# A change to a kernel

A Trainium2 kernel in raw Bass. Each change is traced through the code before it is run; then its result is given, and at the end why.

## The inputs

From the reference program:

~~~python
D_MODEL = 1024
BATCH = 1
SEQ = 512
DEPTH = 1
SB_HEADS = 8
SB_HEAD_DIM = 64
SB_WIDTH = SB_HEADS * SB_HEAD_DIM
SB_BLOCK = 128
GDN_HEADS = 4
GDN_HEAD_DIM = 128
GDN_WIDTH = GDN_HEADS * GDN_HEAD_DIM
GDN_CONV = 4
GDN_CHUNK = 64
D_MIX = SB_WIDTH + GDN_WIDTH
D_IN = 3 * SB_WIDTH + 4 * GDN_WIDTH + 2 * GDN_HEADS
PEER_HEADS = 8
PEER_NKEYS = 128
PEER_EXPERTS = PEER_NKEYS * PEER_NKEYS
PEER_DKEY = 256
PEER_HALF = PEER_DKEY // 2
PEER_TOPK = 16
PEER_TOKEN_BLOCK = 128
EPS = 1e-6
kernel_name = 'hybrid_stickbreak_gdn_peer'
_drawn_inputs = setup_inputs
def setup_inputs(seed: int = 0) -> dict:
    key = jax.random.key(seed)
    ks = jax.random.split(key, 17)
    f32 = jnp.float32
    L = DEPTH
    def nrm(k, shape, scale):
        return jax.random.normal(k, shape, f32) * scale
    def gain(k, shape):
        return 1.0 + 0.02 * jax.random.normal(k, shape, f32)
    dt = jnp.exp(jax.random.uniform(ks[8], (L, GDN_HEADS), f32, math.log(1e-3), math.log(1e-1)))
    return {
        'x': jax.random.normal(ks[0], (BATCH, SEQ, D_MODEL), f32),
        'norm1_g': gain(ks[1], (L, D_MODEL)),
        'w_in': nrm(ks[2], (L, D_MODEL, D_IN), D_MODEL ** -0.5),
        'sb_q_norm_g': gain(ks[3], (L, SB_HEAD_DIM)),
        'sb_k_norm_g': gain(ks[4], (L, SB_HEAD_DIM)),
        'sb_out_norm_g': gain(ks[5], (L, SB_HEAD_DIM)),
        'gdn_conv_w': nrm(ks[6], (L, GDN_CONV, 3 * GDN_WIDTH), GDN_CONV ** -0.5),
        'gdn_a_log': jnp.log(jax.random.uniform(ks[7], (L, GDN_HEADS), f32, 1.0, 16.0)),
        'gdn_dt_bias': dt + jnp.log(-jnp.expm1(-dt)),
        'gdn_out_norm_g': gain(ks[9], (L, GDN_HEAD_DIM)),
        'w_out': nrm(ks[10], (L, D_MIX, D_MODEL), D_MIX ** -0.5),
        'norm2_g': gain(ks[11], (L, D_MODEL)),
        'peer_w_q': nrm(ks[12], (L, D_MODEL, PEER_HEADS * PEER_DKEY), D_MODEL ** -0.5),
        'peer_keys1': nrm(ks[13], (L, PEER_HEADS, PEER_NKEYS, PEER_HALF), PEER_HALF ** -0.5),
        'peer_keys2': nrm(ks[14], (L, PEER_HEADS, PEER_NKEYS, PEER_HALF), PEER_HALF ** -0.5),
        'peer_u': nrm(ks[15], (L, PEER_EXPERTS, D_MODEL), D_MODEL ** -0.5),
        'peer_v': nrm(ks[16], (L, PEER_EXPERTS, D_MODEL), PEER_TOPK ** -0.5),
    }
def setup_inputs(seed=0):
    import zlib
    import numpy as np
    out = dict(_drawn_inputs(seed))
    spreads = {}
    factors = {'sb_q_norm_g': 5.552,
     'sb_k_norm_g': 6.448,
     'sb_out_norm_g': 3.399,
     'gdn_out_norm_g': 15.256,
     'norm2_g': 13.034}
    for name, (base, spread) in spreads.items():
        noise = np.random.default_rng([zlib.crc32(name.encode()), seed]).standard_normal(out[name].shape)
        drawn = base * np.exp(spread * noise) if base else spread * noise
        out[name] = __import__('jax').numpy.asarray(drawn.astype(out[name].dtype))
    for name, factor in factors.items():
        out[name] = (out[name] * factor).astype(out[name].dtype)
    return out
~~~

## The kernel

This version passes the check below. Parts that the changes do not touch are left out, as marked.

~~~python
import math
from contextlib import ExitStack
import concourse.bass as bass
from concourse import mybir
ALU = mybir.AluOpType
ACT = mybir.ActivationFunctionType
AX = mybir.AxisListType
F32 = mybir.dt.float32
I32 = mybir.dt.int32
U32 = mybir.dt.uint32
P = 128
D = 1024
T = 512
NT = T // P
DC = D // P
SBH, SBD = 8, 64
SBW = SBH * SBD
GH, GD = 4, 128
GW = GH * GD
CONV = 4
EPS = 1e-6
COL_GQ, COL_Z = 3 * SBW, 3 * SBW + 3 * GW
COL_AB = COL_Z + GW
PH, NKEYS, HALF, TOPK = 8, 128, 128, 16
KEY_BITS = 7
NS = 2 * PH
SEL = PH * TOPK
NEG = -1.0e30
LOWEST = -3.0e38
NL = 7
KB = 256
GT = 2
NG = NT // GT
TG = GT * P
BLOCK_COL = {"gq": COL_GQ, "gk": COL_GQ + GW, "gv": COL_GQ + 2 * GW, "z": COL_Z,
             "sq": 0, "sk": SBW, "sv": 2 * SBW}
CHANNELS = ("gq", "gk", "gv")
BLOCKS = [["gk", "gq", "gv", "z", "sk", "sq", "sv"], ["sk", "sq", "sv", "gk", "gq", "gv", "z"]]
WCOLS = 256
NBLK = 2 * len(BLOCKS[0])
NUNIT = 2 * NBLK
WRING = [3, 2]
AT_ONCE = [4, 2, 1, 1]
def step_heads(t, i):
    n = AT_ONCE[t]
    return [i % 2 + 2 * (hh + n * (i // 2)) for hh in range(n)]
UH = 2
UK = UH * TOPK
NQ = P // UK
LAG = UK + 4
UNITS = NT * PH // UH
ZG, ZW = 36, 32
CHOOSE_AT, CHOOSE_EVERY = SEL - 20, 14
LINKS = 13
def link_places():
    at = {}
    first = {(i, h): (i - 1) * SEL + CHOOSE_AT + CHOOSE_EVERY * h for i in range(1, NT) for h in range(PH)}
    first.update({(0, h): 24 + CHOOSE_EVERY * (h - 3) for h in range(3, PH)})
    first[0, 2] = 9
    for choice, n in first.items():
        for link in range(LINKS):
            at.setdefault(n + link, []).append(choice + (link,))
    for link in range(LINKS):
        at.setdefault(1 + link // 2, []).append((0, 1, link))
    return at
LINK_AT = link_places()
CHOICES = [(0, 0)] + sorted({choice[:2] for links in LINK_AT.values() for choice in links})
SOFT_BEFORE = 8
WEIGH_BEFORE, WEIGH_AFTER = [UK - 4, UK - 3, UK - 2], [1, 2, 3]
SOFT = {UK * (k + 1) - SOFT_BEFORE: k for k in range(UNITS)}
def spread(main, extra):
    out, j = [], 0
    for i, m in enumerate(main):
        out.append(m)
        want = len(extra) * (i + 1) // len(main)
        out += extra[j:want]
        j = want
    return out
def unit(g, u):
    b, k = divmod(u, 2)
    return BLOCKS[g][b // 2], b % 2, k
def unit_of(g, name, part, k):
    return 4 * BLOCKS[g].index(name) + 2 * part + k
def inverse(t):
    return [("bc", t, 0), ("kk", t, 0)] + [(kind, t, lv) for lv in range(NL) for kind in ("x", "y")]
def recur(t):
    return [("nw", t, 0), ("vn", t, 0), ("os", t, 0), ("st", t, 0), ("on", t, 0)]
def stick(tiles, ahead):
    steps = [(t, i) for t in tiles for i in range(SBH // AT_ONCE[t])]
    out = []
    for k in range(len(steps) + ahead + 1):
        for kind, behind in (("z", 0), ("r", ahead), ("o", ahead + 1), ("sp", 1)):
            if 0 <= k - behind < len(steps):
                out.append((kind,) + steps[k - behind])
    return out
STICKS = [step[1:] for tiles in ([0, 1], [2, 3]) for step in stick(tiles, 2) if step[0] == "z"]
def route(t):
    return [("h2T", t, 0), ("h2T", t, 1), ("q", t, 0), ("q", t, 1), ("s", t, 0), ("q", t, 2), ("s", t, 1),
            ("q", t, 3), ("s", t, 2), ("s", t, 3)]
def first_group():
    after = {0: [("ga", 0, 0)], 1: [("silu", 0, 0), ("ga", 0, 1)], 4: [("silu", 0, 3), ("sqr", 0, 0)],
             5: [("ss", 0, 0), ("silu", 0, 4), ("ga", 0, 2)], 8: [("silu", 0, 7), ("sqr", 0, 1)],
             9: [("ss", 0, 1), ("silu", 0, 8)],
             10: [("silu", 0, 9), ("qk", 0, 0), ("qk", 1, 0)], 13: [("mv", 0, 0)], 14: [("mv", 1, 0), ("mk", 0, 0)],
             15: [("mk", 1, 0)], 18: [("sn", 0, 1)], 19: [("sn", 1, 1)], 20: [("sback", 0, 1)],
             21: [("sback", 1, 1)], 22: [("sn", 0, 0)], 23: [("sn", 1, 0)], 24: [("sback", 0, 0)], 25: [("sback", 1, 0)]}
# ... lines 107 to 125 left out
HELD = {("st", 1, 0): 1, ("add", 1, 0): 8, ("add", 1, 1): 8, ("n2", 1, 0): 8}
LAST_QUERIES = {26: ("q", 0, 3), 27: ("s", 0, 3), 28: ("q", 1, 2), 29: ("s", 1, 2), 30: ("q", 1, 3), 31: ("s", 1, 3)}
# ... lines 128 to 144 left out
SCALE_AT, BEGIN = 32, 40
DELTA = 143
LEVELS = DELTA + 8
RECUR = LEVELS + 4 * NL
MIXED = RECUR + 20
END = MIXED + 14
# ... lines 151 to 206 left out
def layer_kernel(nc, x, norm1_g, w_in, w_ab, sb_q_norm_g, sb_k_norm_g, sb_out_norm_g, gdn_conv_w, gdn_a_log,
                 gdn_dt_bias, gdn_out_norm_g, w_out, norm2_g, peer_w_q, keys_t, peer_u, peer_v, out):
    x_d = x[0].rearrange("(t p) d -> p t d", p=P)
    out_d = out[0].rearrange("(t p) d -> p t d", p=P)
# ... lines 211 to 213 left out
    BEFORE, AT = first_group(), places()
    ORDER = BEFORE + [step for n in sorted(AT) for step in AT[n]]
# ... lines 216 to 222 left out
    BEFORE_USES = {b: max(n for step, (bb, n) in USE.items() if bb == b) for b in (4, 5, 6, 7)}
    UNITS_DONE = [step for step in ORDER if step[0] == "proj" and unit(step[1], step[2])[0] in CHANNELS]
    NORMED = [step for step in ORDER if step[0] == "sn"]
    with ExitStack() as ctx:
        def sb(name, shape, dt=F32):
            return ctx.enter_context(nc.sbuf_tensor(name, shape, dt))
        def sem(name):
            return ctx.enter_context(nc.semaphore(name))
        arena = sb("arena", [P, 211 * KB])
        def at(kb, *shape):
            n = math.prod(shape)
            o = int(kb * KB)
            v = arena[:, o:o + n]
            if len(shape) == 2:
                v = v.rearrange("p (a b) -> p a b", a=shape[0])
            elif len(shape) == 3:
                v = v.rearrange("p (a b c) -> p a b c", a=shape[0], b=shape[1])
            return v
        xs = at(0, NT, D)
        S = at(189, GH, P)
# ... lines 243 to 245 left out
        swap = at(202.5, P)
# ... lines 247 to 271 left out
        def of_tiles(i0, i1, i2, i3):
            return [at(k, GH, P) for k in (i0, i1, i2, i3)]
# ... lines 274 to 285 left out
        UB, VB = 8, 10
        TAIL = NT * SEL - UK
        v_row = [at(16 + 4 * i if i < 8 else 203 + 4 * (i - 8), D) for i in range(VB)]
        u_row = [at(48 + 4 * i, D) for i in range(UB)]
        FIRST = 8
        first_row = [at(k, D) for k in (122, 126, 174, 80, 84, 170, 178, 182)]
        EARLY, EARLY_AT = 8, 29
        zrows = [at(80, UK * ZG), at(84.5, UK * ZG)]
# ... lines 294 to 327 left out
        psum = ctx.enter_context(nc.psum_tensor("psum", [P, 8, 512], F32))
        bank = [psum[:, i] for i in range(8)]
# ... lines 330 to 338 left out
        s = {n: sem(n) for n in (
# ... lines 340 to 343 left out
            "h2_rdy", "h2p_rdy", "e_out", "u_free", "v_free",
            "linked", "weighed", "gel_rdy", "z_clear", "y_half", "y_out", "last_out", "stored")}
        def filled(kind, t, i=0, slot=0):
            b, n = USE[kind, t, i, slot]
            return bank_full[b], n
        def read(kind, t, i=0, slot=0):
            b, n = USE[kind, t, i, slot]
            return bank_read[b], n
        def bank_for(kind, t, i=0, slot=0):
            return bank[USE[kind, t, i, slot][0]]
        def heads(v):
            return v.rearrange("p (h i) -> p h i", h=GH)
        def half_of(v, lv, second):
            return v.rearrange("p (n two z) -> p n two z", two=2, z=1 << lv)[:, :, second]
        def halves_of(v, lv, second):
            return v.rearrange("p h (n two z) -> p (h n) two z", two=2, z=1 << lv)[:, :, second]
        def linked(t, h, link):
            return s["linked"], CHOICES.index((t, h)) * LINKS + link + 1
        def of(g):
            return slice(g * GT, (g + 1) * GT)
        def u_place(n):
            if n < FIRST:
                return first_row[n], first_in[n], 1
            return u_row[n % UB], u_in[n % UB], (n - FIRST) // UB + 1
        def v_place(n):
            m = n - TAIL
            if m < 0:
                return v_row[n % VB], v_in[n % VB], n // VB + 1, n - VB + 1
            s_, turn_ = m % (VB + UB), m // (VB + UB)
            if s_ < UB:
                return u_row[s_], tail_in[s_], turn_ + 1, n - VB - UB + 1 if turn_ else 0
            return v_row[s_ - UB], v_in[s_ - UB], TAIL // VB + turn_ + 1, n - VB - UB + 1
        def unit_rows(j):
            group, place = j % NQ, j // NQ
            return group, place, group * (UK // NQ) + place
        pars = [(cwc[:], gdn_conv_w),
                (abc[:, 0:GH], gdn_a_log[0].partition_broadcast(P)),
                (abc[:, GH:2 * GH], gdn_dt_bias[0].partition_broadcast(P)),
                (ggc[:], gdn_out_norm_g[0].rearrange("(p o) -> p o", o=1))]
        for k, g in enumerate((sb_q_norm_g, sb_k_norm_g, sb_out_norm_g)):
            for half in range(2):
                pars.append((sgc[half * SBD:(half + 1) * SBD, k:k + 1], g[0].rearrange("(p o) -> p o", o=1)))
        block = ctx.enter_context(nc.Block())
        @block.sync
        def _(sp):
            def w_block(g, b):
                block_ = BLOCK_COL[BLOCKS[g][b // 2]] // WCOLS + b % 2
                slot = b % WRING[g]
                if b >= WRING[g]:
                    sp.wait_ge(*filled("proj", g, 2 * (b - WRING[g]) + 1))
                sp.dma_start(wbuf[g][slot], w_in[block_]).then_inc(w_block_in[g][slot], 16)
            for t in range(GT):
                sp.dma_start(xs[:, t], x_d[:, t]).then_inc(x_in[t], 16)
            w_block(0, 0)
            sp.dma_start(g1c[:], norm1_g).then_inc(s["g1_in"], 16)
# ... lines 399 to 403 left out
            for t in range(GT, NT):
                sp.dma_start(xs[:, t], x_d[:, t]).then_inc(x_in[t], 16)
            for c in range(5, DC):
                sp.dma_start(w_out_s[0][c], w_out_d[:, c]).then_inc(s["wout_in"], 16)
# ... lines 408 to 414 left out
            sp.wait_ge(*filled("sback", 1, 0))
            for half in range(2):
                for c in range(DC):
                    sp.dma_start(w_q_h[half][c], w_q_d[:, c, half * NS // 2 * HALF:(half + 1) * NS // 2 * HALF]).then_inc(s["wq_in"], 16)
            sp.dma_start(keysT, keys_t[0].rearrange("a d n -> d a n")).then_inc(s["keys_in"], 16)
            sp.wait_ge(*filled("os", 0))
# ... lines 421 to 425 left out
            sp.dma_start(w_out_s[1][2], w_out_d[:, 2]).then_inc(s["wout_in"], 16)
            for t in range(GT, NT):
                sp.wait_ge(*filled("y", t, NL - 1))
                sp.wait_ge(*read("qk", t))
            for c in (3, 4):
                sp.dma_start(w_out_s[1][c], w_out_d[:, c]).then_inc(s["wout_in"], 16)
            sp.wait_ge(*filled("mk", 3))
            sp.wait_ge(*filled("mv", 3))
            for c in range(5, DC):
                sp.dma_start(w_out_s[1][c], w_out_d[:, c]).then_inc(s["wout_in"], 16)
            sp.wait_ge(*filled("os", 3))
            for c in (0, 1):
                sp.dma_start(w_out_s[1][c], w_out_d[:, c]).then_inc(s["wout_in"], 16)
            sp.wait_ge(*read("st", 3))
            sp.wait_ge(s["on_rdy"], NT)
            for c in (0, 1, 2, 6):
                sp.dma_start(w_q_s[c], w_q_d[:, c]).then_inc(s["wq_in"], 16)
            sp.wait_ge(*filled("mix", 3, 1))
            sp.dma_start(keysT, keys_t[0].rearrange("a d n -> d a n")).then_inc(s["keys_in"], 16)
            sp.wait_ge(*filled("wo", 3, 1))
            for c in (3, 4, 5, 7):
                sp.dma_start(w_q_s[c], w_q_d[:, c]).then_inc(s["wq_in"], 16)
            for i in range(NT):
                for half in range(2 if i < NT - 1 else 1):
                    cols = slice(half * 512, (half + 1) * 512)
                    sp.wait_ge(s["y_out"], 2 * i + half + 1)
                    for q in range(NQ):
                        sp.dma_start(out_d[q * UK:(q + 1) * UK, i, cols], xs[q::NQ, i, cols]).then_inc(s["stored"], 16)
            sp.wait_ge(s["stored"], 16 * 2 * NQ * NT)
        @block.gpsimd
        def _(pool):
            pool.memset(ones[:], 1.0)
            pool.drain()
            def tri(dst, src, op, base, cm, step, fill):
                return pool.affine_select(out=dst, in_=src, compare_op=op, fill=fill, base=base,
                                          pattern=[[step, P]], channel_multiplier=cm)
            tri(ident[:], ones[:], ALU.is_equal, 0, 1, -1, 0.0).then_inc(s["ident_rdy"], 1)
            pool.memset(nones, -1.0)
            pool.memset(sb_mask, 0.0)
            pool.memset(causal_add[:], 0.0)
            pool.memset(lv_mask, 1.0)
            pool.memset(halo, 0.0)
            pool.drain()
            tri(ntri_ge[:], nones, ALU.is_ge, 0, 1, -1, 0.0)
            tri(tri_gt[:], ones[:], ALU.is_gt, 0, 1, -1, 0.0)
            tri(tri_le[:], ones[:], ALU.is_ge, 0, -1, 1, 0.0)
            tri(causal_add[:], causal_add[:], ALU.is_ge, 0, -1, 1, NEG)
            tri(sb_mask, sb_mask, ALU.is_gt, 0, -1, 1, NEG)
            pool.affine_select(out=quarter, in_=ones[:, 0:NQ], compare_op=ALU.is_ge, fill=0.0, base=0,
                               pattern=[[-UK, NQ]], channel_multiplier=1)
            for lv in range(NL):
                z = 1 << lv
                n = P // (2 * z)
                m = lv_mask[:, lv].rearrange("p (b h z) -> p b h z", b=n, h=2)
                pool.memset(m[:, :, 1], 0.0)
                pool.drain()
# ... lines 482 to 486 left out
            pool.affine_select(out=quarter, in_=quarter, compare_op=ALU.is_ge, fill=0.0, base=UK - 1,
                               pattern=[[UK, NQ]], channel_multiplier=-1)
            pool.tensor_copy(swap.rearrange("p (r q) -> p r q", q=NQ), ident[:].rearrange("p (q r) -> p r q", q=NQ))
            pool.iota(iota[:], pattern=[[NKEYS, TOPK]], base=0, channel_multiplier=0,
                      allow_small_or_imprecise_dtypes=True)
            pool.drain()
            pool.engine_nop().then_inc(s["consts"], 1)
            def gather_u(i, c):
                n = i * SEL + c
                if c % TOPK == 0:
                    pool.wait_ge(*linked(i, c // TOPK, 11))
# ... lines 498 to 503 left out
                elif n == 6:
                    for half in range(2):
                        pool.wait_ge(*filled("mix", 1, half))
                elif FIRST <= n < FIRST + UB - 1:
                    pool.wait_ge(s["wo_part"], n - FIRST + 1)
                elif n == FIRST + UB - 1:
                    pool.wait_ge(*filled("wo", 1, 1))
                if n >= FIRST + UB:
                    pool.wait_ge(s["u_free"], n - UB + 1)
                row, landed, _ = u_place(n)
                pool.indirect_dma_start(row, None, u_d, bass.IndirectOffsetOnAxis(ap=eid[i % 2][:, c:c + 1], axis=0)
                                        ).then_inc(landed, 16)
            def gather_v(k, j):
                n = k * UK + j
                at_ = unit_rows(j)[2]
                if j == 0:
                    pool.wait_ge(*linked(k * UH // PH, k * UH % PH + UH - 1, 12))
                row, landed, _, free = v_place(n)
                if free > 0:
                    pool.wait_ge(s["v_free"], free)
                if TAIL <= n < TAIL + UB:
                    pool.wait_ge(s["u_free"], NT * SEL - UB + n - TAIL + 1)
                pool.indirect_dma_start(row, None, v_d,
                                        bass.IndirectOffsetOnAxis(ap=eidT[k % (2 * PH // UH)][:, at_:at_ + 1], axis=0)
                                        ).then_inc(landed, 16)
            for n in range(NT * SEL + LAG):
                if n < NT * SEL:
                    gather_u(*divmod(n, SEL))
                if n == UK // 2:
                    pool.memset(zrows[0], 0.0)
                    pool.memset(zrows[1], 0.0).then_inc(s["z_clear"], 1)
                if n == EARLY_AT:
                    pool.wait_ge(*filled("q", 1, 1))
# ... lines 537 to 541 left out
        def _(pe):
            def claim(kind, t, i=0, slot=0):
                b, n = USE[kind, t, i, slot]
                if n > 1:
                    pe.wait_ge(bank_read[b], n - 1)
                return bank[b]
            def project(g, u):
                name, part, k = unit(g, u)
# ... lines 550 to 562 left out
            def gate_steps(g, i):
                if i == 0:
                    ps = claim("ga", g, 0)
                    pe.wait_ge(s["wab_in"], 16)
                    for dc in range(DC):
                        pe.wait_ge(*read("ht", g, dc))
                    for k in range(GT):
                        for dc in range(DC):
                            mm = pe.matmul(ps[:, k * 2 * GH:(k + 1) * 2 * GH], hT[g][:, dc, k * P:(k + 1) * P], wab[:, dc],
                                           start=dc == 0, stop=dc == DC - 1)
                    mm.then_inc(filled("ga", g, 0)[0], 1)
                elif i == 2:
                    ps = claim("ga", g, 2)
                    pe.wait_ge(s["consts"], 1)
                    pe.wait_ge(s["gate_dve"], 3 * g + 2)
                    gall = g_[:, of(g)].rearrange("p t h -> p (t h)")
                    n = GT * GH
                    pe.matmul(ps[:, 0:n], tri_le[:], gall, start=True, stop=True)
                    pe.matmul(ps[:, n:2 * n], tri_gt[:], gall, start=True, stop=True)
                    pe.matmul(ps[:, 2 * n:3 * n], ones[:], gall, start=True, stop=True).then_inc(filled("ga", g, 2)[0], 1)
            def attention(kind, t, i):
                n, w = STICKS.index((t, i)), AT_ONCE[t] * P
# ... lines 585 to 623 left out
            def delta(kind, t, i):
# ... lines 625 to 701 left out
                elif kind == "os":
# ... lines 703 to 705 left out
                    for h in range(GH):
                        pe.matmul(a[:, cols[h]], qdT[t][:, h], S[:, h], start=True, stop=False)
                        mm = pe.matmul(a[:, cols[h]], attnT[t][:, h], nv[t][:, h], start=False, stop=True)
                    mm.then_inc(filled("os", t)[0], 1)
                elif kind == "st":
                    b = claim("st", t)
                    pe.wait_ge(*read("vn", t))
                    for h in range(GH):
                        mm = pe.matmul(b[:, cols[h]], kd[t][:, h], nv[t][:, h], start=True, stop=True)
                    mm.then_inc(filled("st", t)[0], 1)
            def step_(kind, t, i):
                if kind == "ht":
                    ps = claim("ht", t, i)
                    pe.wait_ge(s["diag_rdy"], t + 1)
                    for k in range(GT):
                        mm = pe.matmul(ps[:, k * P:(k + 1) * P], xs[:, GT * t + k, i * P:(i + 1) * P], diag[t][:, k], start=True, stop=True)
                    mm.then_inc(filled("ht", t, i)[0], 1)
                elif kind == "proj":
# ... lines 724 to 726 left out
                elif kind == "ss":
                    ps = claim("ss", t, i)
                    pe.wait_ge(s["gsq_rdy"], 2 * t + i + 1)
                    for k in range(GT):
                        for h in range(GH):
                            mm = pe.matmul(ps[:, k * GH + h:k * GH + h + 1], gsq[t][:, h, k * P:(k + 1) * P], ones[:, 0:1],
                                           start=True, stop=True)
                    mm.then_inc(filled("ss", t, i)[0], 1)
                elif kind == "sback":
# ... lines 736 to 743 left out
                elif kind == "mix":
# ... lines 745 to 752 left out
                    mm.then_inc(filled("mix", t, i)[0], 1)
                elif kind == "wo" and t == 1:
                    if i == 0:
                        both = [claim("wo", 1, half) for half in range(2)]
                        for a in range(2):
                            pe.wait_ge(*read("mix", 1, a))
                        for c in range(DC):
                            for half in range(2):
                                mm = pe.matmul(both[half], mixT[1][:, c], w_out_s[0][c][:, half * 512:(half + 1) * 512],
                                               start=c == 0, stop=c == DC - 1)
                                if c == DC - 1 and half == 0:
                                    mm.then_inc(filled("wo", 1, 0)[0], 1)
                            if c < DC - 1:
# ... lines 766 to 782 left out
                elif kind == "q":
# ... lines 784 to 786 left out
                            pe.wait_ge(*read("h2T", t, a))
                    if i % 2 == 0:
                        pe.wait_ge(s["wq_in"], 16 * DC * (3 if t >= GT else 1 + i // 2))
                    for j in range(4 * i, 4 * i + 4):
                        for c in range(DC):
                            w = w_q_s[c] if t >= GT else w_q_h[i // 2][c]
                            at_ = j if t >= GT else j % (NS // 2)
                            mm = pe.matmul(ps[:, j % 4 * P:(j % 4 + 1) * P], w[:, at_ * HALF:(at_ + 1) * HALF], h2T[t][:, c],
                                           start=c == 0, stop=c == DC - 1)
                    mm.then_inc(filled("q", t, i)[0], 1)
                elif kind == "s":
                    ps = claim("s", t, i)
                    pe.wait_ge(*read("q", t, i))
                    pe.wait_ge(s["keys_in"], 16 * (t // GT + 1))
                    for j in range(4 * i, 4 * i + 4):
                        mm = pe.matmul(ps[:, j % 4 * NKEYS:(j % 4 + 1) * NKEYS], qs[t % 2][:, j], keysT[:, j], start=True, stop=True)
                    mm.then_inc(filled("s", t, i)[0], 1)
                elif kind in ("bc", "kk", "qk", "x", "y", "mk", "mv", "nw", "vn", "os", "st"):
                    delta(kind, t, i)
            def load_y(i):
                if i:
                    pe.wait_ge(s["y_out"], 2 * i)
                else:
                    for b in (6, 7):
                        pe.wait_ge(bank_read[b], BEFORE_USES[b])
                for half in range(2):
                    pe.wait_ge(*read("wo", i, half))
                    pe.matmul(bank[6 + half], swap, xs[:, i, half * 512:(half + 1) * 512], start=True,
                              stop=False, skip_group_check=True)
            def rows(k, j):
                if j == 0:
                    pe.wait_ge(s["weighed"], 6 * (k + 1))
                last = k % (SEL // UK) == SEL // UK - 1 and j + NQ == UK
                order = [(half, jj) for half in range(2) for jj in range(j, j + NQ)]
                if k * UK + j + NQ == NT * SEL:
                    order = [(half, jj) for jj in range(j, j + NQ) for half in range(2)]
                for half, jj in order:
                    n = k * UK + jj
                    group, place, at_ = unit_rows(jj)
                    z0 = at_ * ZG - place * (ZG - ZW)
                    row, landed, times, _ = v_place(n)
                    if half == 0:
                        pe.wait_ge(landed, 16 * times)
                    mm = pe.matmul(bank[6 + half][group * UK:(group + 1) * UK],
                                   zrows[k % 2][:, z0:z0 + ZW],
                                   row[:, half * 512:(half + 1) * 512],
                                   start=False, stop=last, skip_group_check=True)
                    if half:
                        mm.then_inc(s["v_free"], 1)
                    elif last and jj == j + NQ - 1:
                        mm.then_inc(s["y_half"], 1)
            pe.wait_ge(s["ident_rdy"], 1)
            for step in BEFORE:
                step_(*step)
            for n in range(NT * SEL + LAG):
                i, c = divmod(n - LAG - 2, SEL)
                if c == 0 and 0 <= i < NT:
                    load_y(i)
                for step in AT.get(n, []):
                    step_(*step)
                k, j = divmod(n - LAG, UK)
                if k >= 0 and j % NQ == NQ - 1:
                    rows(k, j - NQ + 1)
        @block.scalar
        def _(act):
            def gate_steps(g, i):
                tiles = of(g)
                if i == 1:
                    act.wait_ge(s["par_in"], 16 * len(pars))
                    act.preload_act_table_set("natural_log_exp_and_others")
                    if g == 0:
                        act.activation(ea, abc[:, 0:GH], ACT.Exp)
                    act.wait_ge(s["gate_dve"], 3 * g + 1)
                    act.activation(gt2[:, tiles], gt2[:, tiles], ACT.Exp)
                    act.activation(gt3[:, tiles], ab[:, tiles, GH:], ACT.Exp, scale=-1.0)
                    act.drain()
                    act.activation(gt2[:, tiles], gt2[:, tiles], ACT.Ln, bias=1.0).then_inc(s["gate_act"], 1)
                elif i == 2:
                    act.wait_ge(*filled("ga", g, 2))
                    act.preload_act_table_set("natural_log_exp_and_others")
                    sums = bank_for("ga", g, 2)[:, 0:3 * GT * GH].rearrange("p (a t h) -> p a t h", a=3, t=GT)
                    act.mul(ngc[:, tiles], sums[:, 0], -1.0)
                    act.activation(egc[:, tiles], sums[:, 0], ACT.Exp)
                    act.activation(ekd[:, tiles], sums[:, 1], ACT.Exp)
                    act.activation(etot[:, tiles], sums[:, 2], ACT.Exp).then_inc(read("ga", g, 2)[0], 1)
                    act.wait_ge(s["rs_rdy"], 2 * g + 1)
                    act.activation(lnrs[:, tiles], rs_k[:, tiles], ACT.Ln).then_inc(s["gate_act"], 1)
            def projected(g, u):
                name, part, k = unit(g, u)
                ps = bank_for("proj", g, u)[:, 0:TG]
# ... lines 877 to 888 left out
            def silu(g, u):
                name, part, k = unit(g, u)
                n = UNITS_DONE.index(("proj", g, u))
                act.wait_ge(s["conv_done"], n + 1)
                dst = {"gk": gkT, "gq": gqT, "gv": gvT}[name][g][:, 2 * part + k]
                act.activation(dst, conv[g][n % 2], ACT.Silu).then_inc(s["silu_done"], 1)
            def attention(kind, t, i):
                n, g = STICKS.index((t, i)), t // GT
                width = (t + 1) * AT_ONCE[t] * P
                if kind == "z":
# ... lines 899 to 901 left out
                    act.wait_ge(*filled("z", t, i))
                    if n >= 2 and g == 0:
                        act.wait_ge(s["r_ps"], n - 1)
                    elif n >= 2:
# ... lines 906 to 921 left out
            def step_(kind, t, i):
                g = t // GT
                if kind == "xsq":
# ... lines 925 to 928 left out
                    for k in range(0 if t else 1, GT):
                        n = GT * t + k
                        act.wait_ge(x_in[n], 16)
                        ins = act.activation(junk[t][k], xs[:, n], ACT.Square, accum_out=xss[:, n:n + 1])
                    ins.then_inc(s["xss_rdy"], 1)
                elif kind == "ht":
                    if t == 0 and i == 0:
                        act.wait_ge(s["g1_in"], 16)
                    act.wait_ge(*filled("ht", t, i))
# ... lines 938 to 1001 left out
                elif kind == "mix":
                    act.wait_ge(*filled("mix", t, i))
                    if t == 3 and i == 0:
                        act.wait_ge(*filled("wo", 2, 1))
                    gain = ggc[:] if i else sgc[:, 2:3]
                    act.activation(mixT[t][:, 4 * i:4 * i + 4], heads(bank_for("mix", t, i)), ACT.Copy, scale=gain
                                   ).then_inc(read("mix", t, i)[0], 1)
                elif kind == "h2T":
                    act.wait_ge(*filled("h2T", t, i))
                    if t == 1 and i == 0:
                        act.wait_ge(s["u_free"], FIRST)
                    elif t and i == 0:
                        act.wait_ge(*filled("q", t - 1, 3))
                    act.copy(h2T[t][:, 4 * i:4 * i + 4], heads(bank_for("h2T", t, i))).then_inc(read("h2T", t, i)[0], 1)
                elif kind == "q":
                    act.wait_ge(*filled("q", t, i))
                    if t >= 2:
                        act.wait_ge(*linked(t - 2, PH - 1, 3))
                    elif t == 1 and i == 0:
                        act.wait_ge(s["u_free"], 2)
                    act.copy(qs[t % 2][:, 4 * i:4 * i + 4], heads(bank_for("q", t, i))).then_inc(read("q", t, i)[0], 1)
                elif kind == "s":
                    act.wait_ge(*filled("s", t, i))
                    act.copy(qs[t % 2][:, 4 * i:4 * i + 4], heads(bank_for("s", t, i))).then_inc(read("s", t, i)[0], 1)
                    if t == 0 and i == 0:
                        load_h2(0)
            def soft(k):
                v = gates[k * UK // SEL % 2][:, k * UK % SEL:k * UK % SEL + UK]
                act.wait_ge(*linked(k * UH // PH, k * UH % PH + UH - 1, 7))
                act.activation(v, v, ACT.Exp).then_inc(s["e_out"], 1)
            def finish(i):
                for half in range(2):
                    if half:
                        act.wait_ge(s["v_free"], SEL * (i + 1))
                    else:
                        act.wait_ge(s["y_half"], i + 1)
                    act.copy(xs[:, i, half * 512:(half + 1) * 512], bank[6 + half]).then_inc(s["y_out"], 1)
            def load_h2(i):
                act.wait_ge(s["h2_rdy"], i + 1)
                if i:
                    act.wait_ge(s["u_free"], i * SEL)
                else:
                    for b in (4, 5):
                        act.wait_ge(bank_read[b], BEFORE_USES[b])
                for half in range(2):
                    ins = act.copy(bank[4 + half], h2[:, half * 512:(half + 1) * 512])
                ins.then_inc(s["h2p_rdy"], 1)
            def gelu(k):
                c = slice(k % (SEL // UK) * UK, (k % (SEL // UK) + 1) * UK)
                act.wait_ge(s["u_free"], (k + 1) * UK)
                act.activation(gel[:, c], dots[:, c], ACT.Gelu).then_inc(s["gel_rdy"], 1)
            for step in BEFORE:
                step_(*step)
            for n in range(NT * SEL + 1):
                i, c = divmod(n, SEL)
                if i and c == 0 and i < NT:
                    load_h2(i)
                if n and n % UK == 0:
                    gelu(n // UK - 1)
                    act.preload_act_table_set("natural_log_exp_and_others")
                if i and c == LAG:
                    finish(i - 1)
                if n in SOFT:
                    soft(SOFT[n])
                for step in AT.get(n, []):
                    step_(*step)
            act.wait_ge(s["y_half"], NT)
            act.copy(xs[:, NT - 1, 0:512], bank[6]).then_inc(s["y_out"], 1)
            act.wait_ge(s["last_out"], 1)
            for q in range(NQ):
                act.dma_start(out_d[q * UK:(q + 1) * UK, NT - 1, 512:1024], xs[q::NQ, NT - 1, 512:1024]).then_inc(s["stored"], 16)
        @block.vector
        def _(dve):
            def rsqrt(dst, v, n, add):
                t = st[:, 2, 0:dst.shape[-1]]
                w = st[:, 1, 0:dst.shape[-1]]
                dve.tensor_scalar(w, v, n, add, ALU.mult, ALU.add)
                dve.drain()
                dve.tensor_scalar(dst.bitcast(I32), w.bitcast(I32), 1, None, ALU.arith_shift_right)
                dve.drain()
                dve.tensor_scalar(dst.bitcast(I32), dst.bitcast(I32), -1.0, float(0x5F3759DF), ALU.mult, ALU.add)
                dve.drain()
                for _ in range(3):
                    dve.tensor_tensor(t, dst, dst, ALU.mult)
                    dve.drain()
                    dve.scalar_tensor_tensor(t, t, -0.5, w, ALU.mult, ALU.mult)
                    dve.drain()
                    dve.scalar_tensor_tensor(dst, t, 1.5, dst, ALU.add, ALU.mult)
                    dve.drain()
            def scale_x(g):
                n = GT * g
                if g == 0:
                    dve.wait_ge(x_in[0], 16)
                    dve.tensor_tensor_reduce(junk[0][0], xs[:, 0], xs[:, 0], 1.0, 0.0, ALU.mult, ALU.add, xss[:, 0:1])
                dve.wait_ge(s["xss_rdy"], g + 1)
                dve.drain()
                rsqrt(xsc[:, n:n + GT], xss[:, n:n + GT], 1.0 / D, EPS)
                if g == 0:
# ... lines 1100 to 1126 left out
            def gate_steps(g, i):
                tiles = of(g)
                if i == 0:
                    dve.wait_ge(*filled("ga", g, 0))
                    dve.wait_ge(s["par_in"], 16 * len(pars))
                    ps = bank_for("ga", g, 0)[:, 0:GT * 2 * GH].rearrange("p (t c) -> p t c", t=GT)
                    dve.tensor_copy(ab[:, tiles], ps).then_inc(read("ga", g, 0)[0], 1)
                    dve.drain()
                    dve.tensor_tensor(gt1[:, tiles], ab[:, tiles, 0:GH], abc[:, GH:].unsqueeze(1).to_broadcast([P, GT, GH]), ALU.add)
                    dve.drain()
                    dve.scalar_tensor_tensor(gt2[:, tiles], gt1[:, tiles], -1.0, gt1[:, tiles], ALU.mult, ALU.min).then_inc(s["gate_dve"], 1)
                elif i == 1:
                    dve.wait_ge(s["gate_act"], 2 * g + 1)
                    dve.drain()
                    dve.scalar_tensor_tensor(gt1[:, tiles], gt1[:, tiles], 0.0, gt2[:, tiles], ALU.max, ALU.add)
                    dve.tensor_scalar(gt3[:, tiles], gt3[:, tiles], 1.0, None, ALU.add)
                    dve.tensor_scalar(nea, ea, -1.0, None, ALU.mult)
                    dve.drain()
                    dve.reciprocal(beta[:, tiles], gt3[:, tiles])
                    dve.tensor_tensor(g_[:, tiles], gt1[:, tiles], nea.unsqueeze(1).to_broadcast([P, GT, GH]), ALU.mult)
                    dve.drain()
                    dve.engine_nop().then_inc(s["gate_dve"], 1)
                else:
                    dve.wait_ge(s["gate_act"], 2 * g + 2)
                    dve.drain()
                    dve.scalar_tensor_tensor(nbe[:, tiles], egc[:, tiles], -1.0, beta[:, tiles], ALU.mult, ALU.mult)
                    dve.tensor_tensor(ekd[:, tiles], ekd[:, tiles], rs_k[:, tiles], ALU.mult)
                    dve.tensor_tensor(brs[:, tiles], beta[:, tiles], rs_k[:, tiles], ALU.mult)
                    dve.tensor_tensor(ngc[:, tiles], ngc[:, tiles], lnrs[:, tiles], ALU.add)
                    dve.drain()
                    dve.tensor_tensor(nbe[:, tiles], nbe[:, tiles], rs_k[:, tiles], ALU.mult)
                    dve.drain()
                    dve.engine_nop().then_inc(s["gate_dve"], 1)
# ... lines 1160 to 1188 left out
            def attention(t, i):
                n, g = STICKS.index((t, i)), t // GT
                width = (t + 1) * AT_ONCE[t] * P
                e, z = ez[g][n % 2][:, 0:width], bank_for("z", t, i)[:, 0:width]
                dve.wait_ge(s["l_rdy"], n + 1)
                if n >= 2:
                    dve.wait_ge(s["r_ps"], n - 1)
                dve.scalar_tensor_tensor(sp_[g][n % 2][:, 0:width], z, 0.0, e, ALU.max, ALU.add).then_inc(s["sp_rdy"], 1)
# ... lines 1197 to 1285 left out
            def norm2(t):
                xt = xs[:, t]
                if t >= 1:
                    dve.wait_ge(s["h2p_rdy"], t)
                    dve.wait_ge(*filled("h2T", t - 1, 1))
                if t == 0:
                    dve.wait_ge(s["g2_in"], 16)
                dve.drain()
                dve.tensor_tensor_reduce(h2, xt, xt, 1.0, 0.0, ALU.mult, ALU.add, st[:, 3, 0:1])
                dve.drain()
                rsqrt(st[:, 0, 0:1], st[:, 3, 0:1], 1.0 / D, EPS)
                dve.scalar_tensor_tensor(h2, xt, st[:, 0, 0:1], g2b, ALU.mult, ALU.mult).then_inc(s["h2_rdy"], 1)
            def step_(kind, t, i):
                g = t // GT
                if kind == "xsc":
                    scale_x(t)
                elif kind == "proj" and unit(t, i)[0] in CHANNELS:
                    conv_unit(t, i)
                elif kind == "ga":
                    gate_steps(t, i)
                elif kind == "ss":
                    lengths(t, i)
                elif kind == "sn":
                    dve.wait_ge(s["sq_rdy"], NORMED.index(("sn", t, i)) + 1)
                    v, sq = stage["sk" if i else "sq"][g], squares[g]
                    if g == 0:
                        v, sq = v[:, t], sq[:, t]
                    norm_heads(v, sq, 1.0 if i else SBD ** -0.5).then_inc(s["snorm"], 1)
                elif kind == "sp":
                    attention(t, i)
                elif kind == "osn" and t >= GT:
                    dve.wait_ge(s["osq_rdy"], t + 1)
                    norm_heads(osb[g] if t >= GT else osb[g][:, t], osb_sq[t], 1.0).then_inc(s["osn_rdy"], 1)
                elif kind == "add":
                    dve.wait_ge(*filled("wo", t, i))
                    xv = xs[:, t, i * 512:(i + 1) * 512]
                    dve.tensor_tensor(xv, xv, bank_for("wo", t, i), ALU.add).then_inc(read("wo", t, i)[0], 1)
                elif kind == "n2":
                    norm2(t)
                elif kind == "choose":
                    for link in range(LINKS):
                        choose(0, 0, link)
                elif kind in ("bc", "kk", "qk", "x", "y", "st", "on"):
                    delta(kind, t, i)
# ... lines 1330 to 1415 left out
            for n in range(NT * SEL):
# ... lines 1417 to 1419 left out
                row, landed, times = u_place(n)
                dve.wait_ge(landed, 16 * times)
                dve.tensor_tensor_reduce(row, row, h2p, 1.0, 0.0, ALU.mult, ALU.add, dots[:, c:c + 1]).then_inc(s["u_free"], 1)
                for step in HELD:
                    if HELD[step] == n:
# ... lines 1425 to 1433 left out
            for link in range(3, 6):
                weigh(UNITS - 1, link)
            dve.wait_ge(s["v_free"], NT * SEL)
            dve.tensor_copy(xs[:, NT - 1, 512:1024], bank[7]).then_inc(s["last_out"], 1)
_OUTS = ((1, T, D), "float32")
def kernel(**inputs):
# ... lines 1440 to 1453 left out
    for name in ("x", "norm1_g", "w_in", "w_ab", "sb_q_norm_g", "sb_k_norm_g", "sb_out_norm_g", "gdn_conv_w", "gdn_a_log",
# ... lines 1455 to 1457 left out
        args.append(nc.dram_tensor(f"in_{name}", v.shape, _mybir.dt.from_np(v.dtype), kind="ExternalInput").ap())
    out = nc.dram_tensor("out_0", _OUTS[0], _mybir.dt.from_np(_np.dtype(_OUTS[1])), kind="ExternalOutput").ap()
# ... lines 1460 to 1463 left out
~~~

## The check

Each version is built for the chip and then run in the instruction-level simulator with its race detector on. The run must end, and the outputs must be finite and agree with the reference within bounds. A version can fail by a data race, a semaphore race, a deadlock, NaN or inf, wrong values, a read of memory that it has not written, or a refusal by the build. The simulator fills memory that was never written with NaN and refuses most reads of bytes that still belong to an earlier tile.

## Change 1, to the kernel above

~~~diff
--- before.py
+++ after.py
@@ -450,8 +450,15 @@
                     cols = slice(half * 512, (half + 1) * 512)
                     sp.wait_ge(s["y_out"], 2 * i + half + 1)
                     for q in range(NQ):
-                        sp.dma_start(out_d[q * UK:(q + 1) * UK, i, cols], xs[q::NQ, i, cols]).then_inc(s["stored"], 16)
-            sp.wait_ge(s["stored"], 16 * 2 * NQ * NT)
+                        if half == 0:
+                            sp.dma_start(out_d[q * UK:(q + 1) * UK, i, cols], xs[q::NQ, i, cols]).then_inc(s["stored"], 16)
+                        else:
+                            sp.dma_start(out_d[q * UK:q * UK + UK // 2, i, cols], xs[P // 2 + q::NQ, i, cols]).then_inc(s["stored"], 16)
+                            sp.dma_start(out_d[q * UK + UK // 2:(q + 1) * UK, i, cols], xs[q:P // 2:NQ, i, cols]).then_inc(s["stored"], 16)
+            sp.wait_ge(s["last_out"], 1)
+            for q in range(NQ):
+                sp.dma_start(out_d[q * UK:q * UK + UK // 2, NT - 1, 512:1024], xs[P // 2 + q::NQ, NT - 1, 512:1024]).then_inc(s["stored"], 16)
+            sp.wait_ge(s["stored"], 16 * 3 * NQ * NT)
         @block.gpsimd
         def _(pool):
             pool.memset(ones[:], 1.0)
@@ -811,29 +818,25 @@
                         pe.wait_ge(bank_read[b], BEFORE_USES[b])
                 for half in range(2):
                     pe.wait_ge(*read("wo", i, half))
-                    pe.matmul(bank[6 + half], swap, xs[:, i, half * 512:(half + 1) * 512], start=True,
+                pe.matmul(bank[6], swap, xs[:, i, 0:512], start=True, stop=False, skip_group_check=True)
+                for low, high in ((0, P // 2), (P // 2, 0)):
+                    pe.matmul(bank[7][low:low + P // 2], swap[:, high:high + P // 2], xs[:, i, 512:1024], start=True,
                               stop=False, skip_group_check=True)
-            def rows(k, j):
+            def row(k, j):
+                n = k * UK + j
                 if j == 0:
                     pe.wait_ge(s["weighed"], 6 * (k + 1))
-                last = k % (SEL // UK) == SEL // UK - 1 and j + NQ == UK
-                order = [(half, jj) for half in range(2) for jj in range(j, j + NQ)]
-                if k * UK + j + NQ == NT * SEL:
-                    order = [(half, jj) for jj in range(j, j + NQ) for half in range(2)]
-                for half, jj in order:
-                    n = k * UK + jj
-                    group, place, at_ = unit_rows(jj)
-                    z0 = at_ * ZG - place * (ZG - ZW)
-                    row, landed, times, _ = v_place(n)
-                    if half == 0:
-                        pe.wait_ge(landed, 16 * times)
-                    mm = pe.matmul(bank[6 + half][group * UK:(group + 1) * UK],
-                                   zrows[k % 2][:, z0:z0 + ZW],
-                                   row[:, half * 512:(half + 1) * 512],
-                                   start=False, stop=last, skip_group_check=True)
+                last = k % (SEL // UK) == SEL // UK - 1 and j + NQ >= UK
+                group, place, at_ = unit_rows(j)
+                z0 = at_ * ZG - place * (ZG - ZW)
+                data, landed, times, _ = v_place(n)
+                pe.wait_ge(landed, 16 * times)
+                for half, g in enumerate((group, (group + NQ // 2) % NQ)):
+                    mm = pe.matmul(bank[6 + half][g * UK:(g + 1) * UK], zrows[k % 2][:, z0:z0 + ZW],
+                                   data[:, half * 512:(half + 1) * 512], start=False, stop=last, skip_group_check=True)
                     if half:
                         mm.then_inc(s["v_free"], 1)
-                    elif last and jj == j + NQ - 1:
+                    elif last and j == UK - 1:
                         mm.then_inc(s["y_half"], 1)
             pe.wait_ge(s["ident_rdy"], 1)
             for step in BEFORE:
@@ -845,8 +848,8 @@
                 for step in AT.get(n, []):
                     step_(*step)
                 k, j = divmod(n - LAG, UK)
-                if k >= 0 and j % NQ == NQ - 1:
-                    rows(k, j - NQ + 1)
+                if k >= 0:
+                    row(k, j)
         @block.scalar
         def _(act):
             def gate_steps(g, i):
@@ -1069,7 +1072,7 @@
             act.copy(xs[:, NT - 1, 0:512], bank[6]).then_inc(s["y_out"], 1)
             act.wait_ge(s["last_out"], 1)
             for q in range(NQ):
-                act.dma_start(out_d[q * UK:(q + 1) * UK, NT - 1, 512:1024], xs[q::NQ, NT - 1, 512:1024]).then_inc(s["stored"], 16)
+                act.dma_start(out_d[q * UK + UK // 2:(q + 1) * UK, NT - 1, 512:1024], xs[q:P // 2:NQ, NT - 1, 512:1024]).then_inc(s["stored"], 16)
         @block.vector
         def _(dve):
             def rsqrt(dst, v, n, add):
~~~

### Trace

1. The hunks in order.
- SP store loop: half 1 now uses two 16-row stores per q, from `xs[P // 2 + q::NQ...]` and `xs[q:P // 2:NQ...]`. A new wait on `last_out` and four more stores follow, and the final count is 3·NQ·NT.
- `load_y`: bank 6 still gets one matmul. Bank 7 gets two matmuls of 64 partitions each, from the swapped halves of `swap`.
- `rows` becomes `row`: one j per call. Half 1 writes quadrant `(group + NQ // 2) % NQ` of bank 7. The `y_half` increment is on j = UK-1.
- PE loop: `row(k, j)` runs at every n, where `rows` ran once per four.
- ACT tail: four stores of 16 rows each.

2. Layout of bank 7. UK = 32 and NQ = 4. `swap` column r*4+q is identity column q*32+r, so bank 6 partition m = 4r+q holds token 32q+r. In bank 7 the pair (low 0, high 64) puts m = 64..127 on partitions 0..63, and the pair (64, 0) puts m = 0..63 on 64..127. So p = (m+64) mod 128. Row j = 5 has group 1 and place 1: half 0 goes to partitions 32..63 and half 1 to g = 3, partitions 96..127. That is the same rotation by 64, and it agrees.

3. Are the stores matched? For q = 1 and r = 0..15, m = 4r+1 and p = 65+4r. That is `xs[65::4]`, 16 rows, into `out_d[32:48]`. For r = 16..31, p = 4(r-16)+1. That is `xs[1:64:4]`, 16 rows, into `out_d[48:64]`. Both match.

4. Counts on `stored`. Tiles 0..2 give 4+8 = 12 DMAs each. Tile 3 gives 4 from the SP loop, 4 from the SP tail and 4 from ACT, which is 12. The total is 48·16 = 768 = 16·3·4·4, so the final wait is met only by all of them. SP's new `last_out` wait is met by DVE's `tensor_copy` of bank 7, which waits only for `v_free`, so no cycle appears.

5. Are the two bank 7 starts legal? Each has K = 128, M = 64 and N = 512, with output at partition 0 or 64. The Trainium skill (PSUM page) says a first matmul clears written bits over the bank times the quadrants it writes. Partitions 0..63 and 64..127 are different quadrants, so the second start does not clear the first. The 32-partition outputs of `row` start at 0, 32, 64 or 96, as column tiles require, and each row uses all 128 array rows, so no different row tiles arise.

6. The zrows window. For j = 5, at_ = 1*8+1 = 9 and z0 = 9*36-4 = 320, covering 320..351. Token group 9 sits at 324..327, which is local columns 4..7. The neighbours, 288..291 and 360..363, are outside it. The formula is unchanged.

7. Now the order of `row` against `load_y`. The unchanged line is `i, c = divmod(n - LAG - 2, SEL)`, with `if c == 0 and 0 <= i < NT: load_y(i)`. LAG = 36, so `load_y(0)` is issued at n = 38, `load_y(1)` at 166, and so on. In the old loop `rows(0, 0)` came at j = 3, n = 39, after `load_y(0)`. In the new one `k, j = divmod(n - LAG, UK)` gives row(0, 0) at n = 36 and row(0, 1) at n = 37. Both stand before `load_y(0)`. At n = 38 `load_y` comes first, then row(0, 2).

8. What becomes of rows 0 and 1 of tile 0? They are added to quadrants 0 and 1 of bank 6 and quadrants 2 and 3 of bank 7 with `start=False`. Then `load_y(0)` overwrites all four quadrants with `start=True`. The two contributions are lost, and each row carries expert outputs for four tokens. The values of eight tokens per tile are therefore wrong by the 32 selections of the unit's two heads. They also skip the waits on `bank_read[6]` and `bank_read[7]`, which sit in `load_y`. Whether other waits cover the last readers there depends on omitted lines.

9. Tile 1 boundary. Row (3, 31) is issued at n = 163, with stop set and `y_half` incremented on its half-0 matmul. At n = 164, k = 4 and j = 0, PE issues row(4, 0), which writes `bank[6][0:32]`. At n = 165 row(4, 1) writes `bank[6][32:64]`. ACT's `finish(0)` waits for `y_half` >= 1 and copies all of bank 6, then waits for `v_free` >= 128 and copies bank 7. Does PE wait for those copies? The only wait on them is `pe.wait_ge(s["y_out"], 2 * i)` inside `load_y(1)`, at n = 166, behind both rows.

10. Could row(4, 0)'s own waits order it? It waits for `weighed` >= 30 and for its V row's landing. Unit 4's weighing needs `gelu(4)`, which ACT issues at n = 160, before `finish(0)` at n = 164; `WEIGH_AFTER` is 1..3, so the weighing sits at n = 161..163. The body of `weigh` is omitted, but the printed ACT order puts `gel_rdy` ahead of the copy, so it cannot imply the copy. The V gather for n = 128 waits for `v_free` >= 119 and for `linked`, and neither `v_free` nor the landing is incremented by the copy. No printed wait closes the pair.

11. The consequence is a PE write and an ACT read in the same bank and quadrant, unordered. The PSUM page of the Trainium skill says any two of these engines on one bank and quadrant at once collide, whatever the columns. For bank 7, ACT's copy waits for `v_free` 128, and that is raised by row(3, 31)'s half 1. Row(4, 0)'s half 1 is the next matmul on that bank and is equally unordered with the copy. Tiles 2 and 3 repeat it at n = 292 and 420.

12. The end of the run: row(15, 31) gives the last `y_half` (4) and `v_free` 512. Matmuls complete in program order by the TensorE page, so both last reads are ordered. This part is sound.

13. Weighing. The rotated layout, the stores and the counts all close. The moved issue point of `row` does not close: two rows of each tile go ahead of `load_y`. That gives an unordered PE write against ACT's copy of banks 6 and 7 at the first tile boundary, met during the run. The lost contributions would show only when outputs are compared. The forecast is a data race, with wrong values behind it.

Verdict before the run: it fails with a data race (chance of passing: 3 in 100).

### Result

The version failed with a data race.

~~~text
PsumBankConflict: PSUM bank conflict (core 0): PE WRITE(psum) and the earlier Activation READ(psum) both use PSUM bank 6, partitions 0-31, and nothing orders them: the earlier instruction is Activation instruction #350 and engine PE is only synchronized with Activation instructions through #349.
Prior Instruction I-9467 : ACT TensorCopy wait:S[y_half]>=1 out=[dt.float32@arena_set:[[54016, 128], [1, 512]]] in=[dt.float32@psum_set+3072:[[4096, 128], [1, 512]]]  update:S[y_out]++1
Current Instruction I-6909 :  PE Matmult wait:S[v_in8]>=208 out=[dt.float32@psum_set+3072:[[4096, 32], [1, 512]]] in=[dt.float32@arena_set+51968:[[54016, 128], [1, 512]], dt.float32@arena_set+20480:[[54016, 128], [1, 32]]] start_tensor_calc=False stop_tensor_calc=False tile_size=(128, 32) tile_position=(0, 0) 
~~~

## Trying a fix

Steps 9 to 11 name the fault: `row(4, 0)` waits for `v_in8` at 16*13 = 208 and writes bank 6, partitions 0-31, while `finish(0)`, waiting for `y_half` >= 1, reads it. `load_y` must precede each tile's first `row`, which also restores step 8's values.

~~~diff
--- before.py
+++ after.py
@@ -843,5 +843,5 @@
                 step_(*step)
             for n in range(NT * SEL + LAG):
-                i, c = divmod(n - LAG - 2, SEL)
+                i, c = divmod(n - LAG, SEL)
                 if c == 0 and 0 <= i < NT:
                     load_y(i)
~~~

`load_y(i)` now comes at n = 36, 164, 292 and 420, ahead of `row`; its `y_out` wait orders both bank copies before the new writes. At 164, `finish(0)` needs only rows already issued, and ACT reaches it before its own steps of that n. The new risk is a left-out PE step at n = 36 or 37 whose bank 6 or 7 read `load_y(0)` awaits, or a weighing wait suited to the old row order; neither seems likely. Chance of passing: 88 in 100.

The patched version passed the check.

The pass confirms that `load_y` at `n - LAG` orders the first rows behind ACT's copies in the simulator; the patched version was not run on a chip. It cures the race and step 8's overwritten rows, and keeps the split into single rows. It gives up the overlap of any PE steps in `AT` at a boundary's first two n with those copies. For `load_y(0)` the ordering wait is on `bank_read`, since `y_out` is waited for only when `i` is not 0.

## Why change 1 failed

The rule that decides the case is in the message: two engines use one bank and quadrant and nothing orders them; the Trainium skill's PSUM page says that two engines there at once raise an error and corrupt reads. In the passing kernel the first `rows` of a tile ran at j = 3, one n behind `load_y`, whose `y_out` wait therefore covered it.

A chip would be harmed: the collision depends on timing, while the lost rows follow from PE's program order.

The trace in hindsight. The forecast was right. Steps 7 and 9 decided it, and step 10 closed the escape through `weighed` and the landing. Step 10 leaned on the left-out calls of `weigh` in DVE's loop for the place of the weighing, and step 6 on where its left-out body writes in `zrows`. Step 8 left open whether other waits cover the last readers at tile 0; the first report is at tile 1, so likely they do. Its lost rows were not run in isolation, but they follow from the printed order of `row` and `load_y`, and the patched version does not have them. The unordered bank 7 pair of step 11 is likewise not named by the message; the patched version has `load_y` ahead of it. The pass supports the rotated layout and store counts of steps 2 to 5 in the simulator only.

To carry over. When a batched step is split so that its parts are issued earlier, compute the first issue index of each part at every tile boundary against the step that initialises the accumulator and carries the wait for its last reader.
